# A change to a kernel

A Trainium2 kernel in raw Bass. Each change is traced through the code before it is run; then its result is given, and at the end why.

## The inputs

From the reference program:

~~~python
D_MODEL = 2048
BATCH = 1
SEQ = 256
DEPTH = 1
DEC_BATCH = 8
DEC_SEQ = 4
PAST_LEN = 2048
PAGE_SIZE = 128
BRANCH_W = D_MODEL // 2
N_BRANCH = 5
S5_GROUP = 16
S5_GROUPS = BRANCH_W // S5_GROUP
S5_STATE = 64
HG_HEADS = 8
HG_DK = BRANCH_W // HG_HEADS
HG_DV = BRANCH_W // HG_HEADS
GLA_HEADS = 4
GLA_KEY_W = BRANCH_W // 2
GLA_DK = GLA_KEY_W // GLA_HEADS
GLA_DV = BRANCH_W // GLA_HEADS
GLA_RANK = 16
GLA_GATE_TEMP = 16.0
LRU_BLOCKS = 8
LRU_BW = BRANCH_W // LRU_BLOCKS
CONV_W = 4
LRU_C = 8.0
N_MEM = 256
MEM_HEADS = 4
MEM_HD = BRANCH_W // MEM_HEADS
CHUNK = 64
EPS = 1e-6
IN_SPLITS = (
    ("a_x", BRANCH_W), ("a_g", BRANCH_W),
    ("b_q", BRANCH_W), ("b_f", BRANCH_W), ("b_i", BRANCH_W), ("b_g", BRANCH_W),
    ("c_q", GLA_KEY_W), ("c_k", GLA_KEY_W), ("c_v", BRANCH_W), ("c_r", GLA_RANK), ("c_g", BRANCH_W),
    ("d_x", BRANCH_W), ("d_g", BRANCH_W),
    ("e_q", BRANCH_W), ("e_g", BRANCH_W),
)
IN_WIDTH = sum(w for _, w in IN_SPLITS)
~~~

The reference program's inputs, by name, type and shape:

~~~text
x_prompt: float32 [1, 256, 2048]
x_sample: float32 [8, 4, 2048]
mem_prompt: float32 [1, 256, 2048]
state_s5_re: float32 [1, 8, 64, 64]
state_s5_im: float32 [1, 8, 64, 64]
state_hgrn: float32 [1, 8, 8, 128, 128]
state_gla: float32 [1, 8, 4, 128, 256]
state_rglru: float32 [1, 8, 1024]
state_conv: float32 [1, 8, 3, 1024]
cache_mem_k: float32 [1, 8, 256, 4, 256]
cache_mem_v: float32 [1, 8, 256, 4, 256]
norm_pre: float32 [1, 2048]
norm_post: float32 [1, 2048]
w_in: float32 [1, 2048, 13328]
s5_lam_re: float32 [1, 64, 64]
s5_lam_im: float32 [1, 64, 64]
s5_log_dt: float32 [1, 64]
s5_b_re: float32 [1, 64, 64, 16]
s5_b_im: float32 [1, 64, 64, 16]
s5_c_re: float32 [1, 64, 16, 64]
s5_c_im: float32 [1, 64, 16, 64]
s5_d: float32 [1, 1024]
s5_w_glu: float32 [1, 1024, 1024]
hg_lb_logits: float32 [1, 1024]
hg_norm: float32 [1, 128]
gla_w_up: float32 [1, 16, 512]
gla_b_up: float32 [1, 512]
gla_norm: float32 [1, 256]
conv_w: float32 [1, 4, 1024]
conv_b: float32 [1, 1024]
lru_w_r: float32 [1, 8, 128, 128]
lru_b_r: float32 [1, 1024]
lru_w_i: float32 [1, 8, 128, 128]
lru_b_i: float32 [1, 1024]
lru_lam: float32 [1, 1024]
mem_norm: float32 [1, 2048]
w_mem_k: float32 [1, 2048, 1024]
w_mem_v: float32 [1, 2048, 1024]
w_branch: float32 [1, 5, 1024, 2048]
w_merge: float32 [1, 2048, 10240]
w_out: float32 [1, 2048, 2048]
~~~

## The kernel

This version passes the check below. Parts that the changes do not touch are left out, as marked.

~~~python
from contextlib import ExitStack
import numpy as np
import concourse.bass as bass
from concourse import mybir
F32 = mybir.dt.float32
F32R = mybir.dt.float32r
ACT = mybir.ActivationFunctionType
ALU = mybir.AluOpType
AX = mybir.AxisListType
P = 128
D_MODEL = 2048
SEQ, NB, NT = 256, 8, 4
TS = NB * NT
T = SEQ + TS
KT = D_MODEL // P
W = D_MODEL // 2
WT = W // P
# ... lines 18 to 25 left out
N_SEQ = 1 + NB
# ... lines 27 to 33 left out
    _u += _n * _nu
    _b += _n * _nb
N_UNITS = _u
# ... lines 37 to 43 stand in the diff
DIAG, CROSS, FINAL = 7, 7, 8
class Chain:
    def __init__(self, eng, sem):
        self.eng, self.sem, self.base, self.k, self.i, self.per = eng, sem, 0, 0, None, 0
    def enter(self, i, per):
        self.base, self.k, self.i, self.per = self.base + self.k, 0, i, per
    def leave(self, n):
        assert self.k == self.per, f"a body has {self.k} links, {self.per} said"
        self.base, self.k, self.i = self.base + n * self.per, 0, None
    def link(self, ins):
        ins.then_inc(self.sem, 1)
        self.k += 1
        at = self.base + self.k
        self.eng.wait_ge(self.sem, at if self.i is None else self.i * self.per + at)
def build(nc, t):
    ctx = ExitStack()
    with ctx:
        def sb(name, shape, dt=F32, stack=ctx):
            return stack.enter_context(nc.sbuf_tensor(name, shape, dt))
        sems = {}
        def S(name):
            if name not in sems:
                sems[name] = ctx.enter_context(nc.semaphore(name))
            return sems[name]
        raw = sb("raw", [P, SLOTS, UK, P])
        w_hi = sb("w_hi", [P, SLOTS, UK, P], F32R)
# ... lines 70 to 77 stand in the diff
        levels = sb("levels", [P, 8, P])
        starts = sb("starts", [P, T])
# ... lines 80 to 82 left out
        in_seq = sb("in_seq", [TS, NB])
        norm_cols = sb("norm_cols", [P, 3, KT])
        zero = sb("zero", [P, 1])
        eps = sb("eps", [P, 1])
        half_pi = sb("half_pi", [P, 1])
# ... lines 88 to 169 left out
        a_st = ExitStack()
        a_p = sb("a_p", [P, 2, 32, 16], F32, a_st)
        a_q = sb("a_q", [P, 2, 32, 16], F32, a_st)
        a_bb = sb("a_bb", [P, 2, WT, 64], F32, a_st)
        a_last = sb("a_last", [P, 2, 32, N_SEQ], F32, a_st)
        a_mag = sb("a_mag", [P, 32], F32, a_st)
        a_inj = a_last[:, :, :, 1:N_SEQ]
        a_d = sb("a_d", [P, WT], F32, a_st)
        a_c = sb("a_c", [P, 2, 32, 16], F32, a_st)
        a_cs = sb("a_cs", [P, 2, 32], F32, a_st)
        a_set_up = ExitStack()
        st_in = sb("st_in", [P, 3, 32], F32, a_set_up)
        ch_in = sb("ch_in", [P, 2, WT, 64], F32, a_set_up)
        ch_dt = sb("ch_dt", [P, WT], F32, a_set_up)[:]
        br_in = sb("br_in", [P, WT, 64], F32, a_set_up)
        bi_in = sb("bi_in", [P, WT, 64], F32, a_set_up)
        h0_in = sb("h0_in", [P, 2, 32, NB], F32, a_set_up)
        st_a, st_th, st_n, st_abs = (sb(f"st_{n}", [P, 32], F32, a_set_up)[:] for n in ("a", "th", "n", "abs"))
        st_tmp = sb("st_tmp", [P, 32, NB], F32, a_set_up)[:]
        ch_a, ch_th, ch_n, ch_mag, ch_sin, ch_cos, ch_abs = (
            sb(f"ch_{n}", [P, WT, 64], F32, a_set_up)[:] for n in ("a", "th", "n", "mag", "sin", "cos", "abs"))
        tab_t1 = sb("tab_t1", [P, 2, 32, 8], F32, a_set_up)
        tab_t2 = sb("tab_t2", [P, 2, 32, 8], F32, a_set_up)
        a_set_up.close()
        st_dt = st_in[:, 2]
# ... lines 195 to 207 stand in the diff
        ps = ctx.enter_context(nc.psum_tensor("ps", [P, 8, 512], F32))
        up = ps[:, 5:7].rearrange("p a c -> p (a c)")
# ... lines 210 to 212 left out
        merge_done = S("merge_done")
# ... lines 214 to 229 left out
        def _(sp):
# ... lines 231 to 237 left out
            with sp.Fori(1, N_UNITS // SLOTS) as i:
# ... lines 239 to 241 left out
        @block.gpsimd
        def _(pool):
# ... lines 244 to 249 stand in the diff
            pool.memset(zero[:], 0.0).then_inc(slots_freed, SLOTS)
            load(norm_cols[:], t["norms"], "norms_landed")
            link(pool.memset(ones[:], 1.0))
            link(pool.memset(eps[:], EPS))
            link(pool.memset(half_pi[:], float(np.pi / 2)))
# ... lines 255 to 278 left out
            pool.memset(zero[:], 0.0).then_inc(S("masks_ready"), 1)
            pool.wait_ge(S("mem_split"), 1)
            with pool.Fori(0, 4) as i:
# ... lines 282 to 285 left out
                wait_before_load("bank_free0", earlier("E", i, 4) + 1)
                wait_before_load("bank_free1", earlier("E", i, 5) + 1)
# ... lines 288 to 290 left out
            pool.wait_ge(merge_done, 16)
# ... lines 292 to 298 left out
            pool.wait_ge(S("d_lo"), WT)
# ... lines 300 to 302 left out
            pool.wait_ge(merge_done, 32)
# ... lines 304 to 306 left out
            with pool.Fori(1, 5) as n:
# ... lines 308 to 310 left out
                wait_before_load("g_stored", i * 32)
                load(g_S0[:], t["gla"][i], "g_S0_landed")
                wait_before_load("g_new", n)
# ... lines 314 to 316 left out
            pool.wait_ge(S("g_stored"), 4 * 32)
            pool.wait_ge(merge_done, 48)
            with pool.Fori(5, 13) as n:
                i = n - 5
                wait_before_load("g_stored", i * 32 + 4 * 32)
                load(g_S0[:, :, 0:P], t["hgrn"][i], "g_S0_landed")
                wait_before_load("g_new", n)
                load(t["out_hg_s"][i], g_S0[:, :, 0:P], "g_stored")
# ... lines 325 to 331 stand in the diff
            load(br_in[:], t["a_br"], "a_params")
            load(bi_in[:], t["a_bi"], "a_params")
# ... lines 334 to 339 stand in the diff
            pool.wait_ge(merge_done, 65)
            load(x_res[:], t["x"], "res_landed")
# ... lines 342 to 345 left out
        def _(act):
            def f(out, in_, func, sem, **kw):
                act.activation(out, in_, func, **kw).then_inc(sem if not isinstance(sem, str) else S(sem), 1)
            def split(stage, i, u0, n):
                for u in range(u0, u0 + n):
                    slot = u % SLOTS
                    nth = i * (UNITS[stage] // SLOTS) + ((UNIT0[stage] + u) // SLOTS + 1)
# ... lines 353 to 358 stand in the diff
                    for d in range(2):
                        gates_done(act, stage, i, half, d)
                        act.wait_ge(merge_done, i * 4 + (16 * m + 2 * half))
# ... lines 362 to 367 stand in the diff
                pair(3, 0, True)
                pair(3, 1, stage != "mA")
            def norm(n, x, sq_, pre, landed_at):
# ... lines 371 to 373 left out
                f(sd[:, 0:n], ps[:, 2, 0:n], ACT.Sqrt, pre + "_sd", scale=1.0 / D_MODEL, bias=eps[:])
# ... lines 375 to 383 left out
            with act.Fori(0, 4) as i:
                for b in range(8):
# ... lines 386 to 389 left out
                    wait_block(act, "E", i, b, 2 * b + 1)
# ... lines 391 to 401 left out
                    if b == 5:
                        act.wait_ge(S("e_max"), i + 1)
                        for tt in range(2):
                            f(prob[:, tt], ps[:, 3, tt * N_MEM:(tt + 1) * N_MEM], ACT.Exp, "e_exp",
                              bias=mx[:, tt:tt + 1], accum_out=rs[:, tt:tt + 1])
                        f(prob[0:TS, 2], ps[0:TS, 5, 0:N_MEM], ACT.Exp, "e_exp",
                          bias=mx[0:TS, 2:3], accum_out=rs[0:TS, 2:3])
# ... lines 409 to 411 left out
                f(pT[:, :, 0:SEQ], ps[:, 2].rearrange("p (a t) -> p a t", a=2), ACT.Copy, "e_pT")
                f(pT[:, :, SEQ:T], ps[:, 4, 0:2 * TS].rearrange("p (a t) -> p a t", a=2), ACT.Copy, "e_pT")
                act.wait_ge(S("e_out"), i + 1)
                f(br_hi[:, bass.ds(i * 2, 2), :], e_out[:], ACT.Copy, "e_hi", scale=0.5)
            merge("mE", 0)
            act.wait_ge(merge_done, 16)
            act.wait_ge(S("d_abs_lam"), 1)
            f(d_sp[:, 0], d_sp[:, 1], ACT.Exp, "d_exp_lam", scale=-1.0)
# ... lines 420 to 426 stand in the diff
                wait_block(act, "D", i, 1, 3)
                f(d_th[:], ps[:, 1, 0:T], ACT.Tanh, "d_th", scale=0.5)
                split("D", i, 6, 2)
                act.wait_ge(S("d_gates"), i + 1)
                act.wait_ge(S("d_halved"), 1)
                f(d_r[:], ps[:, 2, 0:T], ACT.Tanh, "d_r", scale=0.5, bias=d_sp[:, 5, bass.ds(i, 1)])
                f(d_i[:], ps[:, 3, 0:T], ACT.Tanh, "d_i", scale=0.5, bias=d_sp[:, 6, bass.ds(i, 1)])
# ... lines 434 to 441 left out
            def waits(i, nv):
                heads, v0 = heads_before(i, nv)
                def w(name, per=1, k=1):
                    act.wait_ge(S("g_" + name), heads * per + k)
                def wv(name, k):
                    act.wait_ge(S("g_" + name), v0 + k)
                return w, wv
            def split_values(i, nv):
                w, _ = waits(i, nv)
                w("vt")
                for tt in range(2):
                    f(g_vT[:, tt, 0:nv * P], ps[:, 2 + tt, 0:nv * P], ACT.Copy, "g_vT")
                f(g_vT[0:TS, 2, 0:nv * P], ps[0:TS, 4, 0:nv * P], ACT.Copy, "g_vT")
            def distances(i, nv):
                w, _ = waits(i, nv)
# ... lines 457 to 462 stand in the diff
                w("kt")
                f(g_kT[:, 0:2], ps[:, 5, 0:2 * P].rearrange("p (a b) -> p a b", a=2), ACT.Copy, "g_kT")
                f(g_kT[0:TS, 2], ps[0:TS, 5, 2 * P:3 * P], ACT.Copy, "g_kT")
                f(g_att[:, 1], ps[:, 6, 0:P], ACT.Copy, "g_cross_out")
                w("o")
# ... lines 468 to 473 stand in the diff
                w("ln_ms")
                f(g_t[:, 3], g_t[:, 2], ACT.Exp, "g_rstd", scale=-0.5)
                for v in range(nv):
                    wv("out", v + 1)
                    f(br_hi[:, bass.ds(i * nv + v, 1), :], g_o[:, v:v + 1], ACT.Copy, "g_hi")
            act.wait_ge(merge_done, 32)
# ... lines 480 to 482 left out
            f(g_lb[:, 2], g_lb[:, 1], ACT.Exp, "lb_exp")
            with act.Fori(0, 4) as i:
                for b in range(6):
                    if b == 4:
                        split_values(i, 2)
                        distances(i, 2)
                    split("C", i, 4 + 2 * b, 2)
# ... lines 490 to 498 stand in the diff
                        act.wait_ge(S("c_z"), i + 1)
                        bias = g_cols[:, bass.ds(i + 4, 1)]
                        f(g_t[:, 0], ps[:, 7, 0:T], ACT.Abs, "c_abs", bias=bias)
                        f(g_t[:, 2], ps[:, 7, 0:T], ACT.Identity, "c_zb", bias=bias)
                        act.wait_ge(S("c_abs"), i + 1)
                        f(g_t[:, 1], g_t[:, 0], ACT.Exp, "c_w", scale=-1.0)
                        act.wait_ge(S("c_w"), i + 1)
                        f(g_t[:, 3], g_t[:, 1], ACT.Ln, "c_l1", bias=1.0)
                    elif b < 4:
                        f(g_v[:, b - 2], src, ACT.Copy, bank_free[b % 2])
                    else:
                        f(g_e[:, b - 4], src, ACT.Exp, "g_ge", scale=-1.0)
                mix(i, 2)
            merge("mC", 2)
            act.wait_ge(merge_done, 48)
            with act.Fori(0, 8) as i:
                for b in range(4):
                    split("B", i, 4 + 2 * b, 2)
# ... lines 517 to 525 stand in the diff
                        f(g_t[:, 1], g_t[:, 0], ACT.Exp, "b_w", scale=-1.0)
                        act.wait_ge(S("b_w"), i + 1)
                        f(g_t[:, 3], g_t[:, 1], ACT.Ln, "b_l1", bias=1.0)
                    elif b == 1:
                        f(g_q[:], src, ACT.Copy, bank_free[1])
                        act.wait_ge(S("b_kz"), i + 1)
                        f(g_k[:], g_k[:], ACT.Exp, "b_kexp")
                        f(g_t[:, 1], g_t[:, 0], ACT.Exp, "b_em")
                        act.wait_ge(S("b_mixed"), i + 1)
                        f(g_t[:, 3], g_t[:, 1], ACT.Ln, "b_ln")
                    elif b == 2:
                        f(g_v[:, 0], src, ACT.Copy, bank_free[0])
                    else:
                        f(g_e[:, 0], src, ACT.Exp, "g_ge", scale=-1.0)
                split_values(i, 1)
                distances(i, 1)
# ... lines 542 to 568 stand in the diff
                    for j in range(2):
                        f(a_r[:, j], starts[:], ACT.Copy, "a_r", scale=a_mag[:, bass.ds(i * 4 + (2 * pr + j), 1)])
                act.wait_ge(S("a_inner"), i + 1)
                f(a_th, a_gs[:], ACT.Tanh, "a_tanh", scale=float(np.sqrt(2 / np.pi)))
                act.wait_ge(S("a_z2"), i + 1)
                f(z_hi[:, bass.ds(i, 1), :], a_th.unsqueeze(1), ACT.Copy, "a_z_hi", scale=0.5)
            with act.Fori(0, 2) as i:
                split("glu", i, 0, 4)
# ... lines 577 to 583 left out
            act.wait_ge(merge_done, 80)
# ... lines 585 to 600 left out
        def _(dve):
            ch = Chain(dve, S("dve_steps"))
            link = ch.link
            def sg(ins, name):
                ins.then_inc(S(name) if isinstance(name, str) else name, 1)
            def mul(out, a, b):
                return dve.tensor_tensor(out, a, b, ALU.mult)
            def add(out, a, b):
                return dve.tensor_tensor(out, a, b, ALU.add)
            def sub(out, a, b):
                return dve.tensor_tensor(out, a, b, ALU.subtract)
            def ts(out, a, s1, s2, op0, op1=ALU.bypass):
                return dve.tensor_scalar(out, a, s1, s2, op0, op1)
            def stt(out, a, s, b, op0, op1):
                return dve.scalar_tensor_tensor(out=out, in0=a, scalar=s, in1=b, op0=op0, op1=op1)
            def split(stage, i, u0, n):
                for u in range(u0, u0 + n):
                    slot = u % SLOTS
                    dve.wait_ge(hi_ready, at(stage, i, u) + 1)
                    sg(sub(w_lo[:, slot], raw[:, slot], w_hi[:, slot].bitcast(F32)), lo_ready)
            def low(dst, src, scale, high):
                return stt(dst, src, scale, high.bitcast(F32), ALU.mult, ALU.subtract)
            def merge(stage, m):
                def pair(i, half, ahead):
                    split(stage, i, 4 + 6 * half, 2)
                    for d in range(2):
                        if ahead:
                            split(stage, i, 6 + 6 * half + 2 * d, 2)
                        nth = 2 * half + d
                        dve.wait_ge(slots_freed, at(stage, i, 4 + 6 * half + d) + (1 + SLOTS))
                        wait_taken(dve, stage, i, nth)
                        sg(stt(half_out[:], gate_t[:, d], 1.0, ps[:, 2 + d, 0:T], ALU.add, ALU.mult), "weighed")
                        dve.wait_ge(S("weighed"), i * 4 + (16 * m + nth + 1))
                        dst, src = acc[:, bass.ds(i * 4 + nth, 1), :], half_out[:].unsqueeze(1)
                        if m == 0:
                            ins = ts(dst, src, 0.5, None, ALU.mult)
                        else:
# ... lines 638 to 643 stand in the diff
                pair(3, 0, True)
                pair(3, 1, stage != "mA")
            def norm(n, x, sq_, pre, gains):
# ... lines 647 to 649 left out
                link(dve.reciprocal(rstd[:, 0:n], sd[:, 0:n]))
# ... lines 651 to 661 left out
            with dve.Fori(0, 4) as i:
# ... lines 663 to 681 left out
                wait_taken(dve, "E", i, 6)
                wait_taken(dve, "E", i, 7)
# ... lines 684 to 708 left out
            with dve.Fori(0, WT) as i:
                ch.enter(i, LINKS["D"])
                split("D", i, 4, 2)
                wait_taken(dve, "D", i, 0)
                link(dve.tensor_copy(d_xs[:, :, 0:3], d_cbuf[:, bass.ds(i, 1)].rearrange("p a b c -> p (a b) c")))
                xp, xs = xc[:, 0:SEQ], by_seq(xc)
                for j in range(4):
                    w = d_cols[:, j, bass.ds(i, 1)]
                    if j == 0:
                        bias = d_cols[:, 4, bass.ds(i, 1)]
# ... lines 719 to 762 left out
            def mix(stage, i, nv):
                heads, v0 = heads_before(i, nv)
                def w(name, per=1, k=1):
                    dve.wait_ge(S("g_" + name), heads * per + k)
                def wv(name, k):
                    dve.wait_ge(S("g_" + name), v0 + k)
# ... lines 769 to 868 left out
            with dve.Fori(0, 8) as i:
# ... lines 870 to 874 left out
                sg(ts(g_t[:, 0], g_g[:], -1.0, 40.0, ALU.mult, ALU.min), "b_kz")
                bound, rest = g_lb[:, 0, bass.ds(i, 1)], g_lb[:, 1, bass.ds(i, 1)]
                dve.wait_ge(S("b_em"), i + 1)
                sg(ts(g_t[:, 1], g_t[:, 1], bound, rest, ALU.mult, ALU.add), "b_mixed")
                link(ts(g_k[:], g_k[:], rest, None, ALU.mult))
                dve.wait_ge(S("b_ln"), i + 1)
                link(add(g_g[:], g_g[:], g_t[:, 3]))
# ... lines 882 to 953 stand in the diff
                for k in range(2):
# ... lines 955 to 979 stand in the diff
                    sg(mul(a_t2[:], x, sin), "a_x_used")
                    dve.wait_ge(S("a_x_used"), i * 2 + (pr + 1))
                    dve.wait_ge(S("a_y_part"), i * 2 + pr)
                    link(add(a_m[:, 0], a_t1[:, 0], a_t2[:, 1]))
                    link(sub(a_m[:, 1], a_t1[:, 1], a_t2[:, 0]))
                    for k in range(2):
                        first = a_m[:, k, :, SEQ:T].rearrange("p j (b t) -> p j b t", t=NT)[:, :, :, 0]
                        link(add(first, first, a_inj[:, k, bass.ds(i * 4 + 2 * pr, 2), :]))
                    dve.wait_ge(S("a_r"), i * 4 + (2 * pr + 2))
                    for k in range(2):
                        sg(dve.tensor_tensor_scan(a_g[:, k].rearrange("p j t -> p (j t)"), a_r[:].rearrange("p j t -> p (j t)"),
# ... lines 991 to 997 stand in the diff
                    tiles = bass.ds(i * 4 + 2 * pr, 2)
                    link(dve.tensor_copy(a_last[:, :, tiles, 0:1], a_m[:, :, :, SEQ - 1:SEQ]))
                    for k in range(2):
                        link(ts(a_last[:, k, tiles, 1:N_SEQ],
                                a_m[:, k, :, SEQ:T].rearrange("p j (b t) -> p j b t", t=NT)[:, :, :, NT - 1], 1.0, None, ALU.mult))
                dve.wait_ge(S("a_y_part"), i * 2 + 2)
                link(stt(a_y[:], a_ud[:], a_d[:, bass.ds(i, 1)], ps[:, 6, 0:T], ALU.mult, ALU.add))
# ... lines 1005 to 1033 left out
        def _(pe):
            def mm(out, a, b, start=True, stop=True):
                return pe.matmul(out, a, b, start=start, stop=stop)
            def sg(ins, name):
                ins.then_inc(S(name) if isinstance(name, str) else name, 1)
            def project(stage, i, b, u0, n_units, x_hi, x_lo, n, bank=None):
                if bank is None:
                    bank = b % 2
                    pe.wait_ge(bank_free[bank], earlier(stage, i, b))
                for u in range(n_units):
                    slot = (u0 + u) % SLOTS
                    pe.wait_ge(lo_ready, at(stage, i, u0 + u) + 1)
                    for k in range(UK):
                        kt = u * UK + k
                        first, last = kt == 0, kt == n_units * UK - 1
                        mm(ps[:, bank, 0:n], w_hi[:, slot, k], x_hi[:, kt], first, False)
                        mm(ps[:, bank, 0:n], w_lo[:, slot, k], x_hi[:, kt], False, False)
                        ins = mm(ps[:, bank, 0:n], w_hi[:, slot, k], x_lo[:, kt], False, last)
                    sg(ins, slots_freed)
            def merge(stage, m):
                def pair(i, half, ahead):
                    pe.wait_ge(merge_done, i * 4 + (16 * m + 2 * half))
                    for d in range(2):
                        project(stage, i, None, 4 + 6 * half + d, 1, br_hi, br_lo, T, bank=2 + d)
                    if ahead:
                        for d in range(2):
                            project(stage, i, 2 * half + 2 + d, 6 + 6 * half + 2 * d, 2, h_hi, h_lo, T)
# ... lines 1061 to 1076 left out
            with pe.Fori(0, 4) as i:
# ... lines 1078 to 1080 left out
                wait_taken(pe, "E", i, 3)
# ... lines 1082 to 1098 left out
                wait_taken(pe, "E", i, 5)
# ... lines 1100 to 1136 left out
            pe.wait_ge(S("d_lo"), WT)
            merge("mD", 1)
            def mix(stage, i, nv, values, rest):
                heads, v0 = heads_before(i, nv)
                def w(name, per=1, k=1):
                    pe.wait_ge(S("g_" + name), heads * per + k)
                def wv(name, k):
                    pe.wait_ge(S("g_" + name), v0 + k)
# ... lines 1145 to 1151 stand in the diff
                    ins = pe.transpose(ps[0:TS, 4, v * P:(v + 1) * P], g_v[:, v, SEQ:T], ident[:])
                sg(ins, "g_vt")
                for b in range(values + 1, rest + 1):
                    project(stage, i, b, 2 * b, 2, h_hi, h_lo, T)
# ... lines 1156 to 1202 left out
            for n, part in enumerate((h_hi, h_lo)):
                for k in range(KT):
                    ins = mm(ps[0:GLA_RANK, 2, 0:T], g_wr[:, k], part[:, k].bitcast(F32), n + k == 0, n == 1 and k == KT - 1)
            sg(ins, "c_rT_raw")
# ... lines 1207 to 1213 stand in the diff
            merge("mC", 2)
            with pe.Fori(0, 8) as i:
                mix("B", i, 1, 2, 4)
# ... lines 1217 to 1223 stand in the diff
                def inputs(pr):
                    pe.wait_ge(S("a_x_used"), i * 2 + pr)
                    for k in range(2):
                        for j in range(2):
                            lhsT = a_B[:, k, 2 * (2 * pr + j):2 * (2 * pr + j) + 2, :].rearrange("p g s -> p (g s)")
                            ins = mm(ps[:, 2 + 2 * k + j, 0:T], lhsT, a_ud[:])
                    sg(ins, "a_x")
                def outputs(pr):
                    pe.wait_ge(S("a_H"), i * 2 + (pr + 1))
                    for k in range(2):
                        for j in range(2):
                            ins = mm(ps[:, 6, 0:T], a_C[:, k, 2 * pr + j], a_m[:, k, j],
# ... lines 1236 to 1241 stand in the diff
                outputs(1)
            pe.wait_ge(S("a_z_lo"), WT)
            with pe.Fori(0, 2) as i:
                for b in range(4):
                    pe.wait_ge(S("glu_th"), i * 4 + max(b - 1, 0))
                    project("glu", i, None, b, 1, z_hi, z_lo, T, bank=2 + b % 2)
            pe.wait_ge(S("glu_lo"), WT)
# ... lines 1249 to 1261 left out
def tiles(a):
# ... lines 1263 to 1342 left out
    return tuple(np.ascontiguousarray(a) for a in result)
~~~

## The check

Each version is built for the chip and then run in the instruction-level simulator with its race detector on. The run must end, and the outputs must be finite and agree with the reference within bounds. A version can fail by a data race, a semaphore race, a deadlock, NaN or inf, wrong values, a read of memory that it has not written, or a refusal by the build. The simulator fills memory that was never written with NaN and refuses most reads of bytes that still belong to an earlier tile.

## Change 1, to the kernel above

~~~diff
--- before.py
+++ after.py
@@ -37,7 +37,7 @@
 UNIT0["glu"] += 4
 N_BLOCKS = {name: nb for name, _, _, nb in STAGES}
 HALVES = [64, 32, 16, 8, 4, 2, 1]
-LINKS = {"E": 5, "D": 19, "C": 14, "B": 13, "A": 46}
+LINKS = {"E": 5, "D": 19, "C": 14, "B": 13, "P": 9, "A": 24}
 ROUND = 12582912.0
 TWO_PI = (6.28125, 0.0019350051879882812, 3.0199159819567e-07)
 PI_IN = 3.1415925
@@ -70,8 +70,12 @@
         w_lo = sb("w_lo", [P, SLOTS, UK, P], F32R)
         h_hi = sb("h_hi", [P, KT, T], F32R)
         h_lo = sb("h_lo", [P, KT, T], F32R)
-        br_hi = sb("br_hi", [P, WT, T], F32R)
-        br_lo = sb("br_lo", [P, WT, T], F32R)
+        br_st = ExitStack()
+        br_hi = sb("br_hi", [P, WT, T], F32R, br_st)
+        br_lo = sb("br_lo", [P, WT, T], F32R, br_st)
+        br_st.close()
+        spare = sb("spare", [P, WT * T])
+        a_P = sb("a_P", [P, 2, 2, 2, T])
         acc = sb("acc", [P, KT, T])
         ident = sb("ident", [P, P])
         ones = sb("ones", [P, P])
@@ -195,13 +199,14 @@
         z_hi = sb("z_hi", [P, WT, T], F32R, a_st)
         z_lo = sb("z_lo", [P, WT, T], F32R, a_st)
         zg = sb("zg", [P, WT, T], F32, a_st)
-        a_P = sb("a_P", [P, 2, 2, T], F32, a_st)
         a_t1 = sb("a_t1", [P, 2, 2, T], F32, a_st)
         a_t2 = sb("a_t2", [P, 2, 2, T], F32, a_st)
         a_m = sb("a_m", [P, 2, 2, T], F32, a_st)
         a_g = sb("a_g", [P, 2, 2, T], F32, a_st)
         a_r = sb("a_r", [P, 2, T], F32, a_st)
         a_B = sb("a_B", [P, 2, 8, 64], F32, a_st)
+        rot_1, rot_2 = (spare[:, n * 512:(n + 1) * 512].rearrange("p (k q r) -> p k q r", k=2, q=16) for n in range(2))
+        p_tile, q_tile = (spare[:, n * 128:(n + 1) * 128].rearrange("p (k j r) -> p k j r", k=2, j=4) for n in (8, 9))
         a_C = levels[:].rearrange("p (k j) s -> p k j s", k=2)
         a_y, a_ud, a_gs, a_gate, a_th = rstd, half_out, sd, chunks, gate_t[:, 0]
         a_st.close()
@@ -244,6 +249,10 @@
             link = Chain(pool, S("pool_steps")).link
             def load(dst, src, name):
                 pool.dma_start(dst, src).then_inc(S(name), 16)
+            def tt(op, out, a, b):
+                return pool.tensor_tensor(out, a, b, op)
+            def ts(out, a, s1, s2, op0, op1=ALU.bypass):
+                return pool.tensor_scalar(out, a, s1, s2, op0, op1)
             def wait_before_load(sem, count):
                 pool.wait_ge(slots_freed, 1)
                 pool.wait_ge(S(sem), count)
@@ -325,7 +334,7 @@
                 wait_before_load("g_Sp", n)
                 load(t["out_hg_p"][i], g_Sp[:, 0:P], "g_stored")
             pool.wait_ge(S("g_stored"), 12 * 32)
-            pool.wait_ge(merge_done, 64)
+            pool.wait_ge(S("g_lo"), 16)
             load(st_in[:], t["a_state"], "a_params")
             load(ch_in[:], t["a_chan"], "a_params")
             load(ch_dt, t["a_chan_dt"], "a_params")
@@ -334,6 +343,96 @@
             load(h0_in[:], t["a_h0"], "a_params")
             load(a_d[:], t["a_d"], "a_params")
             load(a_c[:], t["a_c"], "a_params")
+            pool.wait_ge(S("a_params"), 16 * 8)
+            pool.wait_ge(S("a_dt"), 2)
+            for lr, li, dt, a, th, n, turns in ((st_in[:, 0], st_in[:, 1], st_dt, st_a, st_th, st_n, st_abs),
+                                                (ch_in[:, 0], ch_in[:, 1], ch_dt.unsqueeze(2).to_broadcast([P, WT, 64]),
+                                                 ch_a, ch_th, ch_n, ch_abs)):
+                link(tt(ALU.mult, a, lr, dt))
+                link(tt(ALU.mult, th, li, dt))
+                link(ts(n, th, float(1 / (2 * np.pi)), ROUND, ALU.mult, ALU.add))
+                link(ts(n, n, -ROUND, None, ALU.add))
+                for part in TWO_PI:
+                    link(ts(turns, n, -part, None, ALU.mult))
+                    link(tt(ALU.add, th, th, turns))
+                ts(th, th, -PI_IN, PI_IN, ALU.max, ALU.min).then_inc(S("a_theta"), 1)
+            pool.wait_ge(S("a_trig"), 8)
+            lr, li = ch_in[:, 0], ch_in[:, 1]
+            link(tt(ALU.mult, ch_cos, ch_cos, ch_mag))
+            link(tt(ALU.mult, ch_sin, ch_sin, ch_mag))
+            link(ts(ch_cos, ch_cos, -1.0, None, ALU.add))
+            link(tt(ALU.mult, ch_a, lr, lr))
+            link(tt(ALU.mult, ch_n, li, li))
+            tt(ALU.add, ch_a, ch_a, ch_n).then_inc(S("a_square"), 1)
+            pool.wait_ge(S("a_inverse"), 1)
+            link(tt(ALU.mult, ch_th, ch_cos, lr))
+            link(tt(ALU.mult, ch_n, ch_sin, li))
+            link(tt(ALU.add, ch_th, ch_th, ch_n))
+            link(tt(ALU.mult, ch_th, ch_th, ch_a))
+            link(tt(ALU.mult, ch_abs, ch_sin, lr))
+            link(tt(ALU.mult, ch_n, ch_cos, li))
+            link(tt(ALU.subtract, ch_abs, ch_abs, ch_n))
+            link(tt(ALU.mult, ch_abs, ch_abs, ch_a))
+            link(tt(ALU.mult, ch_mag, ch_th, br_in[:]))
+            link(tt(ALU.mult, ch_n, ch_abs, bi_in[:]))
+            link(tt(ALU.subtract, a_bb[:, 0], ch_mag, ch_n))
+            link(tt(ALU.mult, ch_mag, ch_th, bi_in[:]))
+            link(tt(ALU.mult, ch_n, ch_abs, br_in[:]))
+            link(tt(ALU.add, a_bb[:, 1], ch_mag, ch_n))
+            link(tt(ALU.mult, st_a, a_mag[:], a_cs[:, 0]))
+            link(tt(ALU.mult, st_n, a_mag[:], a_cs[:, 1]))
+            ar, ai = (x.unsqueeze(2).to_broadcast([P, 32, NB]) for x in (st_a, st_n))
+            link(tt(ALU.mult, a_inj[:, 0], h0_in[:, 0], ar))
+            link(tt(ALU.mult, st_tmp, h0_in[:, 1], ai))
+            link(tt(ALU.subtract, a_inj[:, 0], a_inj[:, 0], st_tmp))
+            link(tt(ALU.mult, a_inj[:, 1], h0_in[:, 1], ar))
+            link(tt(ALU.mult, st_tmp, h0_in[:, 0], ai))
+            link(tt(ALU.add, a_inj[:, 1], a_inj[:, 1], st_tmp))
+            link(ts(a_c[:, 1], a_c[:, 1], -1.0, None, ALU.mult))
+            for table in (a_p, a_q):
+                link(pool.memset(table[:, 0, :, 0:1], 1.0))
+                link(pool.memset(table[:, 1, :, 0:1], 0.0))
+                for m in (1, 2, 4, 8):
+                    old = table[:, :, :, 0:m]
+                    new = table[:, :, :, m:2 * m]
+                    c, s = (a_cs[:, k].unsqueeze(1).unsqueeze(3).to_broadcast([P, 2, 32, m]) for k in range(2))
+                    t1, t2 = tab_t1[:, :, :, 0:m], tab_t2[:, :, :, 0:m]
+                    link(tt(ALU.mult, t1, old, c))
+                    link(tt(ALU.mult, t2, old, s))
+                    link(tt(ALU.subtract, new[:, 0], t1[:, 0], t2[:, 1]))
+                    link(tt(ALU.add, new[:, 1], t1[:, 1], t2[:, 0]))
+                    link(tt(ALU.mult, st_a, a_cs[:, 0], a_cs[:, 0]))
+                    link(tt(ALU.mult, st_n, a_cs[:, 1], a_cs[:, 1]))
+                    link(tt(ALU.mult, a_cs[:, 1], a_cs[:, 0], a_cs[:, 1]))
+                    link(ts(a_cs[:, 1], a_cs[:, 1], 2.0, None, ALU.mult))
+                    link(tt(ALU.subtract, a_cs[:, 0], st_a, st_n))
+            pool.memset(zero[:], 0.0).then_inc(S("a_set_up"), 1)
+            pool.wait_ge(S("a_set_up"), 1)
+            pool.memset(zero[:], 0.0).then_inc(S("a_P_used"), 2)
+            pool.wait_ge(merge_done, 64)
+            pool_ch = Chain(pool, S("a_P_steps"))
+            with pool.Fori(0, WT) as i:
+                pool_ch.enter(i, LINKS["P"])
+                tiles = bass.ds(i * 4, 4)
+                pool.tensor_copy(p_tile, a_p[:, :, tiles, :])
+                pool_ch.link(pool.tensor_copy(q_tile, a_q[:, :, tiles, :]))
+                for pr in range(2):
+                    pool.wait_ge(S("a_P_used"), i * 2 + (pr + 1))
+                    for j in range(2):
+                        n = 2 * pr + j
+                        p = p_tile[:, :, n].unsqueeze(2).to_broadcast([P, 2, 16, 16])
+                        q = [q_tile[:, k, n].unsqueeze(1).unsqueeze(3).to_broadcast([P, 2, 16, 16]) for k in range(2)]
+                        row = lambda k: a_P[:, pr, k, j, 0:SEQ].rearrange("p (q r) -> p q r", q=16)
+                        tt(ALU.mult, rot_1, p, q[0])
+                        pool_ch.link(tt(ALU.mult, rot_2, p, q[1]))
+                        tt(ALU.subtract, row(0), rot_1[:, 0], rot_2[:, 1])
+                        pool_ch.link(tt(ALU.add, row(1), rot_1[:, 1], rot_2[:, 0]))
+                    for k in range(2):
+                        ins = tt(ALU.mult, a_P[:, pr, k, :, SEQ:T].rearrange("p j (b t) -> p j b t", t=NT),
+                                 a_P[:, pr, k, :, 0:NT].unsqueeze(2).to_broadcast([P, 2, NB, NT]),
+                                 ones[:, 0:2 * TS].rearrange("p (j b t) -> p j b t", j=2, t=NT))
+                    ins.then_inc(S("a_P_ready"), 1)
+            pool_ch.leave(WT)
             pool.wait_ge(S("a_z_lo"), WT)
             load(t["out_s5"], a_last[:], "a_stored")
             pool.wait_ge(S("a_stored"), 16)
@@ -353,6 +452,21 @@
                     act.wait_ge(landed[slot], nth * 16)
                     act.wait_ge(slots_freed, at(stage, i, u) + 1)
                     f(w_hi[:, slot], raw[:, slot], ACT.Copy, hi_ready)
+            def time_steps():
+                act.wait_ge(S("a_params"), 16 * 8)
+                f(st_dt, st_dt, ACT.Exp, "a_dt")
+                f(ch_dt, ch_dt, ACT.Exp, "a_dt")
+            def decays_and_rotations():
+                act.wait_ge(S("a_theta"), 2)
+                f(a_mag[:], st_a, ACT.Exp, "a_trig")
+                f(a_cs[:, 1], st_th, ACT.Sin, "a_trig")
+                f(st_abs, st_th, ACT.Abs, "a_trig")
+                f(ch_mag, ch_a, ACT.Exp, "a_trig")
+                f(ch_sin, ch_th, ACT.Sin, "a_trig")
+                f(ch_abs, ch_th, ACT.Abs, "a_trig")
+                act.wait_ge(S("a_trig"), 6)
+                f(a_cs[:, 0], st_abs, ACT.Sin, "a_trig", scale=-1.0, bias=half_pi[:])
+                f(ch_cos, ch_abs, ACT.Sin, "a_trig", scale=-1.0, bias=half_pi[:])
             def merge(stage, m):
                 def pair(i, half, ahead):
                     split(stage, i, 4 + 6 * half, 2)
@@ -362,6 +476,14 @@
                         f(gate_t[:, d], ps[:, d, 0:T], ACT.Tanh, bank_free[d], scale=0.5)
                         if ahead:
                             split(stage, i, 6 + 6 * half + 2 * d, 2)
+                if stage == "mB":
+                    for n in range(2 * 4):
+                        pair(n // 2, n % 2, True)
+                        if n == 0:
+                            time_steps()
+                        elif n == 2:
+                            decays_and_rotations()
+                    return
                 with act.Fori(0, 3) as i:
                     pair(i, 0, True)
                     pair(i, 1, True)
@@ -420,7 +542,6 @@
             act.wait_ge(S("d_pad"), 1)
             with act.Fori(0, WT) as i:
                 wait_block(act, "D", i, 0, 1)
-                act.wait_ge(S("d_lo"), i)
                 f(d_xp[:, 3:3 + SEQ], ps[:, 0, 0:SEQ], ACT.Copy, "d_xp")
                 f(d_xs[:, :, 3:3 + NT], ps[:, 0, SEQ:T].rearrange("p (b t) -> p b t", t=NT), ACT.Copy, bank_free[0])
                 split("D", i, 4, 2)
@@ -457,6 +578,7 @@
                 w("D")
                 f(g_X[:, 0:5, 0:SEQ], g_X[:, 0:5, 0:SEQ], ACT.Exp, "g_E")
                 f(g_X[:, 5:9, :], g_X[:, 5:9, :], ACT.Exp, "g_E")
+                w("new", 1, 0)
                 f(g_eb[:], by_seq(g_b)[:, :, NT - 1], ACT.Exp, "g_E")
             def mix(i, nv):
                 w, wv = waits(i, nv)
@@ -468,6 +590,7 @@
                 for v in range(nv):
                     f(g_o2[:, v], ps[:, 2 + v, 0:T], ACT.Square, "g_sq")
                 w("Sp_raw")
+                w("stored", 32, 0)
                 f(g_Sp[:, 0:nv * P], ps[:, 4, 0:nv * P], ACT.Copy, "g_Sp")
                 w("ssq")
                 f(g_t[:, 2], ps[:, 7, 0:T], ACT.Ln, "g_ln_ms", scale=1.0 / (nv * P), bias=eps[:])
@@ -490,9 +613,6 @@
                     wait_block(act, "C", i, b, 2 * b + 1)
                     src = ps[:, b % 2, 0:T]
                     if b == 0:
-                        act.wait_ge(S("g_lo"), i * 2)
-                        act.wait_ge(S("g_new"), i)
-                        act.wait_ge(S("g_stored"), i * 32)
                         f(g_q[:], src, ACT.Copy, bank_free[0], scale=P ** -0.5)
                     elif b == 1:
                         f(g_k[:], src, ACT.Copy, bank_free[1])
@@ -517,9 +637,6 @@
                     wait_block(act, "B", i, b, 2 * b + 1)
                     src = ps[:, b % 2, 0:T]
                     if b == 0:
-                        act.wait_ge(S("g_lo"), i + 8)
-                        act.wait_ge(S("g_new"), i + 4)
-                        act.wait_ge(S("g_stored"), i * 32 + 4 * 32)
                         f(g_t[:, 2], src, ACT.Copy, "b_zb")
                         f(g_t[:, 0], src, ACT.Abs, bank_free[0])
                         wait_taken(act, "B", i, 0)
@@ -542,27 +659,14 @@
                 mix(i, 1)
             merge("mB", 3)
             act.wait_ge(merge_done, 64)
-            act.wait_ge(S("a_params"), 16 * 8)
-            f(st_dt, st_dt, ACT.Exp, "a_dt")
-            f(ch_dt, ch_dt, ACT.Exp, "a_dt")
-            act.wait_ge(S("a_theta"), 2)
-            f(a_mag[:], st_a, ACT.Exp, "a_trig")
-            f(a_cs[:, 1], st_th, ACT.Sin, "a_trig")
-            f(st_abs, st_th, ACT.Abs, "a_trig")
-            f(ch_mag, ch_a, ACT.Exp, "a_trig")
-            f(ch_sin, ch_th, ACT.Sin, "a_trig")
-            f(ch_abs, ch_th, ACT.Abs, "a_trig")
-            act.wait_ge(S("a_trig"), 6)
-            f(a_cs[:, 0], st_abs, ACT.Sin, "a_trig", scale=-1.0, bias=half_pi[:])
-            f(ch_cos, ch_abs, ACT.Sin, "a_trig", scale=-1.0, bias=half_pi[:])
             act.wait_ge(S("a_set_up"), 1)
             with act.Fori(0, WT) as i:
                 split("A", i, 4, 2)
                 wait_block(act, "A", i, 0, 1)
-                act.wait_ge(S("a_z_lo"), i)
                 f(a_ud[:], ps[:, 0, 0:T], ACT.Copy, bank_free[0])
                 split("A", i, 6, 2)
                 wait_block(act, "A", i, 1, 3)
+                act.wait_ge(S("a_z_lo"), i)
                 f(a_th, ps[:, 1, 0:T], ACT.Tanh, "a_gate_th", scale=0.5)
                 for pr in range(2):
                     act.wait_ge(S("a_scanned"), i * 4 + 2 * pr)
@@ -638,6 +742,13 @@
                             ins = stt(dst, src, 0.5, dst, ALU.mult, ALU.add)
                         sg(ins, merge_done)
                         dve.wait_ge(merge_done, i * 4 + (16 * m + nth + 1))
+                if stage == "mB":
+                    for n in range(2 * 4):
+                        pair(n // 2, n % 2, True)
+                        if n == 4:
+                            dve.wait_ge(S("a_square"), 1)
+                            sg(dve.reciprocal(ch_a, ch_a), "a_inverse")
+                    return
                 with dve.Fori(0, 3) as i:
                     pair(i, 0, True)
                     pair(i, 1, True)
@@ -882,72 +993,9 @@
                 mix("B", i, 1)
             ch.leave(8)
             merge("mB", 3)
-            dve.wait_ge(S("a_params"), 16 * 8)
-            dve.wait_ge(S("a_dt"), 2)
-            for lr, li, dt, a, th, n in ((st_in[:, 0], st_in[:, 1], st_dt, st_a, st_th, st_n),
-                                         (ch_in[:, 0], ch_in[:, 1], ch_dt.unsqueeze(2).to_broadcast([P, WT, 64]),
-                                          ch_a, ch_th, ch_n)):
-                link(mul(a, lr, dt))
-                link(mul(th, li, dt))
-                link(ts(n, th, float(1 / (2 * np.pi)), ROUND, ALU.mult, ALU.add))
-                link(ts(n, n, -ROUND, None, ALU.add))
-                for part in TWO_PI:
-                    link(stt(th, n, -part, th, ALU.mult, ALU.add))
-                sg(ts(th, th, -PI_IN, PI_IN, ALU.max, ALU.min), "a_theta")
-            dve.wait_ge(S("a_trig"), 8)
-            lr, li = ch_in[:, 0], ch_in[:, 1]
-            link(mul(ch_cos, ch_cos, ch_mag))
-            link(mul(ch_sin, ch_sin, ch_mag))
-            link(ts(ch_cos, ch_cos, -1.0, None, ALU.add))
-            link(mul(ch_a, lr, lr))
-            link(mul(ch_n, li, li))
-            link(add(ch_a, ch_a, ch_n))
-            link(dve.reciprocal(ch_a, ch_a))
-            link(mul(ch_th, ch_cos, lr))
-            link(mul(ch_n, ch_sin, li))
-            link(add(ch_th, ch_th, ch_n))
-            link(mul(ch_th, ch_th, ch_a))
-            link(mul(ch_abs, ch_sin, lr))
-            link(mul(ch_n, ch_cos, li))
-            link(sub(ch_abs, ch_abs, ch_n))
-            link(mul(ch_abs, ch_abs, ch_a))
-            link(mul(ch_mag, ch_th, br_in[:]))
-            link(mul(ch_n, ch_abs, bi_in[:]))
-            link(sub(a_bb[:, 0], ch_mag, ch_n))
-            link(mul(ch_mag, ch_th, bi_in[:]))
-            link(mul(ch_n, ch_abs, br_in[:]))
-            link(add(a_bb[:, 1], ch_mag, ch_n))
-            link(mul(st_a, a_mag[:], a_cs[:, 0]))
-            link(mul(st_n, a_mag[:], a_cs[:, 1]))
-            ar, ai = (x.unsqueeze(2).to_broadcast([P, 32, NB]) for x in (st_a, st_n))
-            link(mul(a_inj[:, 0], h0_in[:, 0], ar))
-            link(mul(st_tmp, h0_in[:, 1], ai))
-            link(sub(a_inj[:, 0], a_inj[:, 0], st_tmp))
-            link(mul(a_inj[:, 1], h0_in[:, 1], ar))
-            link(mul(st_tmp, h0_in[:, 0], ai))
-            link(add(a_inj[:, 1], a_inj[:, 1], st_tmp))
-            link(ts(a_c[:, 1], a_c[:, 1], -1.0, None, ALU.mult))
-            for table in (a_p, a_q):
-                link(dve.memset(table[:, 0, :, 0:1], 1.0))
-                link(dve.memset(table[:, 1, :, 0:1], 0.0))
-                for m in (1, 2, 4, 8):
-                    old = table[:, :, :, 0:m]
-                    new = table[:, :, :, m:2 * m]
-                    c, s = (a_cs[:, k].unsqueeze(1).unsqueeze(3).to_broadcast([P, 2, 32, m]) for k in range(2))
-                    t1, t2 = tab_t1[:, :, :, 0:m], tab_t2[:, :, :, 0:m]
-                    link(mul(t1, old, c))
-                    link(mul(t2, old, s))
-                    link(sub(new[:, 0], t1[:, 0], t2[:, 1]))
-                    link(add(new[:, 1], t1[:, 1], t2[:, 0]))
-                    link(mul(st_a, a_cs[:, 0], a_cs[:, 0]))
-                    link(mul(st_n, a_cs[:, 1], a_cs[:, 1]))
-                    link(stt(a_cs[:, 1], a_cs[:, 0], 2.0, a_cs[:, 1], ALU.mult, ALU.mult))
-                    link(sub(a_cs[:, 0], st_a, st_n))
-            sg(dve.memset(zero[:], 0.0), "a_set_up")
             dve.wait_ge(S("a_set_up"), 1)
             with dve.Fori(0, WT) as i:
                 ch.enter(i, LINKS["A"])
-                split("A", i, 4, 4)
                 for k in range(2):
                     sg(mul(a_B[:, k], a_bb[:, k, bass.ds(i, 1), :].to_broadcast([P, 8, 64]),
                            in_group[:].unsqueeze(2).to_broadcast([P, 8, 64])), "a_B")
@@ -955,25 +1003,12 @@
                     sg(mul(a_C[:, k].rearrange("p j (g o) -> p j g o", g=8),
                            a_c[:, k, bass.ds(i * 4, 4), :].unsqueeze(2).to_broadcast([P, 4, 8, 16]),
                            st_group[:].unsqueeze(3).to_broadcast([P, 4, 8, 16])), "a_C")
+                split("A", i, 4, 4)
                 dve.wait_ge(S("a_gate_th"), i + 1)
                 sg(stt(a_gate[:], a_th, 1.0, ps[:, 1, 0:T], ALU.add, ALU.mult), bank_free[1])
                 for pr in range(2):
-                    for j in range(2):
-                        tile = bass.ds(i * 4 + (2 * pr + j), 1)
-                        p = a_p[:, :, tile, :].to_broadcast([P, 2, 16, 16])
-                        q = [a_q[:, k, tile, :].rearrange("p a q -> p (a q)").unsqueeze(1).unsqueeze(3).to_broadcast([P, 2, 16, 16])
-                             for k in range(2)]
-                        t1, t2 = (x.rearrange("p a b t -> p (a b t)")[:, 0:512].rearrange(
-                            "p (a q r) -> p a q r", a=2, q=16) for x in (a_t1[:], a_t2[:]))
-                        link(mul(t1, p, q[0]))
-                        link(mul(t2, p, q[1]))
-                        row = lambda k: a_P[:, k, j, 0:SEQ].rearrange("p (q r) -> p q r", q=16)
-                        link(sub(row(0), t1[:, 0], t2[:, 1]))
-                        link(add(row(1), t1[:, 1], t2[:, 0]))
-                    for k in range(2):
-                        link(dve.tensor_copy(a_P[:, k, :, SEQ:T].rearrange("p j (b t) -> p j b t", t=NT),
-                                             a_P[:, k, :, 0:NT].unsqueeze(2).to_broadcast([P, 2, NB, NT])))
-                    cos, sin = (a_P[:, k].unsqueeze(1).to_broadcast([P, 2, 2, T]) for k in range(2))
+                    cos, sin = (a_P[:, pr, k].unsqueeze(1).to_broadcast([P, 2, 2, T]) for k in range(2))
+                    dve.wait_ge(S("a_P_ready"), i * 2 + (pr + 1))
                     dve.wait_ge(S("a_x"), i * 2 + (pr + 1))
                     x = ps[:, 2:6, 0:T].rearrange("p (k j) t -> p k j t", k=2)
                     link(mul(a_t1[:], x, cos))
@@ -991,7 +1026,8 @@
                                                   a_m[:, k].rearrange("p j t -> p (j t)"), 0.0, ALU.mult, ALU.add), "a_scanned")
                     dve.wait_ge(S("a_scanned"), i * 4 + (2 * pr + 2))
                     link(mul(a_t1[:], a_g[:], cos))
-                    link(mul(a_t2[:], a_g[:], sin))
+                    sg(mul(a_t2[:], a_g[:], sin), "a_P_used")
+                    dve.wait_ge(S("a_P_used"), i * 2 + (pr + 3))
                     link(sub(a_m[:, 0], a_t1[:, 0], a_t2[:, 1]))
                     sg(add(a_m[:, 1], a_t1[:, 1], a_t2[:, 0]), "a_H")
                     dve.wait_ge(S("a_H"), i * 2 + (pr + 1))
@@ -1145,7 +1181,9 @@
                 for b in range(2, values + 1):
                     project(stage, i, b, 2 * b, 2, h_hi, h_lo, T)
                 wait_taken(pe, stage, i, values)
-                wv("lo", 0)
+                wv("out", 0)
+                w("new", 1, 0)
+                w("Sp", 1, 0)
                 for v in range(nv):
                     for tt in range(2):
                         pe.transpose(ps[:, 2 + tt, v * P:(v + 1) * P], g_v[:, v, tt * P:(tt + 1) * P], ident[:])
@@ -1207,7 +1245,7 @@
             pe.wait_ge(S("c_rT"), 1)
             with pe.Fori(0, 4) as i:
                 pe.wait_ge(S("c_wu_landed"), i * 16 + 16)
-                pe.wait_ge(S("g_lo"), i * 2)
+                pe.wait_ge(S("g_out"), i * 2)
                 sg(mm(ps[:, 7, 0:T], g_wu[:], g_r[:]), "c_z")
                 mix("C", i, 2, 3, 6)
             pe.wait_ge(S("g_lo"), 8)
@@ -1217,7 +1255,6 @@
             pe.wait_ge(S("g_lo"), 16)
             merge("mB", 3)
             with pe.Fori(0, WT) as i:
-                project("A", i, 2, 4, 2, h_hi, h_lo, T)
                 wait_taken(pe, "A", i, 0)
                 pe.wait_ge(S("a_B"), i * 2 + 2)
                 pe.wait_ge(S("a_C"), i * 2 + 2)
@@ -1236,6 +1273,7 @@
                                      pr + k + j == 0, pr + k + j == 3)
                     sg(ins, "a_y_part")
                 inputs(0)
+                project("A", i, 2, 4, 2, h_hi, h_lo, T)
                 inputs(1)
                 project("A", i, 3, 6, 2, h_hi, h_lo, T)
                 outputs(0)
~~~

### Trace

1. The hunks, in order.
 - `LINKS`: "A" goes from 46 to 24, and "P" is new with 9.
 - `br_hi`/`br_lo` move to `br_st`, which is closed at once. `spare` and an enlarged `a_P` follow, and the old `a_P` leaves `a_st`. `rot_1`, `rot_2`, `p_tile` and `q_tile` are views of `spare`.
 - Pool gains `tt`/`ts`. Its parameter loads wait on `g_lo` 16 instead of `merge_done` 64. It takes over the S5 set-up and a loop that builds `a_P`.
 - ACT: time steps and rotations go inside merge mB, which is unrolled. Waits leave D, C and B, new ones enter `distances` and `mix`, and the `a_z_lo` wait moves down.
 - DVE: merge mB is unrolled with one reciprocal, the set-up is removed, `split("A")` moves below `a_B`/`a_C`, and rotation reads `a_P[:, pr]`.
 - PE: `g_lo` waits become `g_out`, `g_new` and `g_Sp`. `project("A", i, 2, ...)` moves after `inputs(0)`.

2. Layout. `br_hi` and `br_lo` are each 8*288 = 2304 words. `spare` is 2304 and `a_P` is 2*2*2*288 = 2304, so the two land on the old pair and `acc` does not move. Views: `rot_1` 0–511, `rot_2` 512–1023, `p_tile` 1024–1151, `q_tile` 1152–1279, all inside 2304. The shapes 2*16*16 = 512 and 2*4*16 = 128 agree. `a_st` only shrinks.

3. Can Pool write those bytes while mB still reads `br_hi`? `pool.wait_ge(merge_done, 64)` stands before the Pool loop. The 64th increment is DVE's, after it read the last product of br in PSUM. PE's remaining work ahead uses `h_hi`/`h_lo`. The set-up before that wait touches only `a_st` and `a_set_up` buffers and `zero`. Later br writes belong to glu, after all of A; DVE waits on `a_P_ready` for each half, so Pool has finished by then. The glu lines themselves are left out.

4. Link counts. "P": one for `q_tile`, and 2 pr * 2 j * 2 = 8, giving 9. "A": 46 less 2*(8+2) = 20 for the moved rotations, less 2 for `a_t2` now on `a_P_used`, giving 24. Both agree with `leave`.

5. `a_P_used`. Pool's memset adds 2. Trip 0 waits for 1 and 2, both met by it. Trip 1, pr 0 waits for 3, which is DVE's increment on `mul(a_t2[:], a_g[:], sin)` at trip 0, pr 0; its `cos` reader was linked before. Trip 7, pr 1 waits for 16, met by DVE's 14th. DVE's own wait `i * 2 + (pr + 3)` asks 3, 4, ..., 18. Could DVE's first increment meet Pool's wait for 1? No: DVE first needs `a_P_ready` 1, which follows that wait.

6. Unlinked Pool pairs: `tt(ALU.mult, rot_1, p, q[0])` carries no increment, only `rot_2` does. Does `row(0)` then read `rot_1` safely? The Trainium skill's TensorE page gives GPSIMD as strict FIFO per Q7 core, and the GPSIMD page warns that consecutive Pool instructions are no barrier between cores. Here each partition stays on its own core, and the second instruction completes only when all eight cores are done, so the link covers both. The same holds for `p_tile`, `row(0)` and the k = 0 multiply. A detector stricter than per-engine order would be the exposure.

7. Operands and arithmetic. Every Pool operand is in SBUF. `p` is [P,2,16] broadcast over q, and `q` is broadcast over k and r, as before. `ones[:, 0:64]` is 2*8*4 and holds 1.0, so the multiply is a copy. `turns = -part*n` and then an add replaces the fused form; the doubled sine product is multiplied and then scaled by 2. The same values result to rounding.

8. Early loads. Do `a_st` loads hit g buffers still in use? `g_lo` 16 is the last head's (4*2 + 8), after `g_hi`, and `g_stored` 384 covers all stores. The DVE lines of `mix` are left out; nothing printed reads g buffers after that.

9. Deadlock in mB. ACT after pair 0 waits for 8 loads (128), which do not depend on mB. Pool needs `a_dt` 2 and gives `a_theta` 2; ACT after pair 2 gives `a_trig` 8; Pool gives `a_square`; DVE after pair 4 gives `a_inverse`. ACT's pair 2 waits for nothing that stands behind DVE's wait for `a_square`, which comes only after pair 4. No cycle. The unrolled indices 0–3 with halves 0 and 1 repeat the old order, `ahead` included. Only Pool raises `a_set_up`, after a fully linked chain, and the A loops of ACT and DVE wait for it.

10. A loop on ACT: `a_ud` is now written without `a_z_lo`. At trip 1, have `inputs(1)` and the `a_y` product of trip 0 finished, with block 2 projected before `inputs(1)`? ACT at the end of trip 0 waits `a_inner` 1; the `a_y` stt is linked earlier on DVE and itself waits `a_y_part` 2, which PE raises after `inputs(1)`. `a_th` still has `a_z_lo`. Closed by `act.wait_ge(S("a_inner"), i + 1)`, provided its increment stands after the stt in the unprinted lines.

11. A loop on PE and DVE: `inputs(0)` needs `a_B` and `a_C`, which now precede DVE's `split`. DVE's split of units 6 and 7 needs ACT's `split("A", i, 6, 2)`, after `a_ud` only. Hence `project("A", i, 2)` cannot starve. Unit order is unchanged, so `slots_freed` counts hold. Bank 0 is refilled after `wait_taken(pe, "A", i, 0)`.

12. C and B. Block 0's waits go; ACT at the end of a head has waited `g_out`, so DVE's gated output is done before `g_q`, `g_t` and `g_e` are rewritten. `g_eb` gains `g_new` at `heads`, `g_Sp` gains `g_stored` at heads*32. Pool waits that full count before issuing the next head's stores, so no later DMA fills it. PE transposes into banks 2–4 wait `g_out`, `g_new` and `g_Sp`; at C head 1 that is 2, 1, 1. The bank 7 `c_z` waits `g_out` 2i, after ACT's `Ln` read.

13. D loses `d_lo` before `d_xp`. At trip 1 ACT has passed `d_gates` 1, which comes after the convolution if the gates read its result. Lines 434–441 and 719–762, with the last readers of `d_xs` and `d_th`, are left out.

14. Forecast: no step ends in a failure. The riskiest new access is Pool writing `a_P` over `br_lo`, closed by `merge_done` 64 and `a_P_used`. The residual doubt is a race in unprinted D or `mix` lines.

Verdict before the run: it passes the check (chance of passing: 80 in 100).

### Result

The version passed the check.

## Why change 1 passed

A near version was refused by the build:

~~~text
ValueError: I-348: Engine Pool is invalid for TensorScalarPtr instruction. Must be DVE. A scalar_tensor_tensor runs only on the Vector engine (DVE), and the compiler refuses the program. Use nc.vector.scalar_tensor_tensor
  line 1359, in kernel: build(nc, t)
  line 245, in build: @block.gpsimd
  line 356, in _: link(stt(th, n, -part, th, ALU.mult, ALU.add))
  line 255, in stt: return pool.scalar_tensor_tensor(out=out, in0=a, scalar=s, in1=b, op0=op0, op1=op1)
~~~

From that version to this one (the hunks that bear on the fault; 17 others are left out):

~~~diff
--- before.py
+++ after.py
@@ -38,5 +38,5 @@
 N_BLOCKS = {name: nb for name, _, _, nb in STAGES}
 HALVES = [64, 32, 16, 8, 4, 2, 1]
-LINKS = {"E": 5, "D": 19, "C": 14, "B": 13, "P": 9, "A": 46}
+LINKS = {"E": 5, "D": 19, "C": 14, "B": 13, "P": 9, "A": 24}
 ROUND = 12582912.0
 TWO_PI = (6.28125, 0.0019350051879882812, 3.0199159819567e-07)
@@ -252,6 +254,4 @@
             def ts(out, a, s1, s2, op0, op1=ALU.bypass):
                 return pool.tensor_scalar(out, a, s1, s2, op0, op1)
-            def stt(out, a, s, b, op0, op1):
-                return pool.scalar_tensor_tensor(out=out, in0=a, scalar=s, in1=b, op0=op0, op1=op1)
             def wait_before_load(sem, count):
                 pool.wait_ge(slots_freed, 1)
@@ -346,7 +346,7 @@
             pool.wait_ge(S("a_params"), 16 * 8)
             pool.wait_ge(S("a_dt"), 2)
-            for lr, li, dt, a, th, n in ((st_in[:, 0], st_in[:, 1], st_dt, st_a, st_th, st_n),
-                                         (ch_in[:, 0], ch_in[:, 1], ch_dt.unsqueeze(2).to_broadcast([P, WT, 64]),
-                                          ch_a, ch_th, ch_n)):
+            for lr, li, dt, a, th, n, turns in ((st_in[:, 0], st_in[:, 1], st_dt, st_a, st_th, st_n, st_abs),
+                                                (ch_in[:, 0], ch_in[:, 1], ch_dt.unsqueeze(2).to_broadcast([P, WT, 64]),
+                                                 ch_a, ch_th, ch_n, ch_abs)):
                 link(tt(ALU.mult, a, lr, dt))
                 link(tt(ALU.mult, th, li, dt))
@@ -354,5 +354,6 @@
                 link(ts(n, n, -ROUND, None, ALU.add))
                 for part in TWO_PI:
-                    link(stt(th, n, -part, th, ALU.mult, ALU.add))
+                    link(ts(turns, n, -part, None, ALU.mult))
+                    link(tt(ALU.add, th, th, turns))
                 ts(th, th, -PI_IN, PI_IN, ALU.max, ALU.min).then_inc(S("a_theta"), 1)
             pool.wait_ge(S("a_trig"), 8)
@@ -403,9 +404,10 @@
                     link(tt(ALU.mult, st_a, a_cs[:, 0], a_cs[:, 0]))
                     link(tt(ALU.mult, st_n, a_cs[:, 1], a_cs[:, 1]))
-                    link(stt(a_cs[:, 1], a_cs[:, 0], 2.0, a_cs[:, 1], ALU.mult, ALU.mult))
+                    link(tt(ALU.mult, a_cs[:, 1], a_cs[:, 0], a_cs[:, 1]))
+                    link(ts(a_cs[:, 1], a_cs[:, 1], 2.0, None, ALU.mult))
                     link(tt(ALU.subtract, a_cs[:, 0], st_a, st_n))
             pool.memset(zero[:], 0.0).then_inc(S("a_set_up"), 1)
+            pool.wait_ge(S("a_set_up"), 1)
             pool.memset(zero[:], 0.0).then_inc(S("a_P_used"), 2)
-            pool.wait_ge(S("a_set_up"), 1)
             pool.wait_ge(merge_done, 64)
             pool_ch = Chain(pool, S("a_P_steps"))
~~~

The likeliest place to break was moving the S5 set-up from DVE to Pool, because its fused steps used `scalar_tensor_tensor`. The near version kept them, as `link(stt(th, n, -part, th, ALU.mult, ALU.add))`, through a Pool helper calling `pool.scalar_tensor_tensor`. Its message names that line and states the deciding rule: the instruction runs only on DVE. The kernel before change 1 issued the same step through `dve`, which protected it.

This version has no such helper. `link(ts(turns, n, -part, None, ALU.mult))` and `link(tt(ALU.add, th, th, turns))` replace it, and the doubled sine becomes a `tt` multiply and a `ts` by 2.0. The scratch `turns` is `st_abs` or `ch_abs`. ACT first writes both after `act.wait_ge(S("a_theta"), 2)`, and Pool next writes `ch_abs` after `a_trig` 8, so no clash arises.

The near version also still had `"A": 46`; its DVE loop is not printed here, so whether `leave` would have asserted next is open. That is not run: the refusal came earlier, in the Pool block. Here 46 - 20 - 2 = 24 agrees.

For ordering, `pool.wait_ge(merge_done, 64)` keeps Pool off the shared bytes while mB reads `br_hi` and `br_lo`.

On a chip. No chip run of this version is shown, and a pass in the simulator leaves that open.

The trace in hindsight. The forecast was right. Steps 3, 5 and 9 carried it: the overlay ordering, the `a_P_used` counts (trip 7 needs 16, DVE's 14th plus 2; DVE's last wait is 18) and the cycle-free handshake in mB. Step 7 came nearest the near version's fault: it described the split multiply and add but tested only that operands are in SBUF, not which instructions Pool accepts. Steps 3, 8, 10 and 13 leaned on left-out lines for glu, the DVE mix, `a_inner` and D. The pass settles those doubts, and the detector doubt in step 6, for the simulator only.

To carry over. When set-up code moves from the Vector engine to Pool, check each instruction kind, not just its operands, against what Pool accepts. A `scalar_tensor_tensor` must be split or stay on the Vector engine; where the split needs scratch, as `turns` here, the scratch's other users must be ordered.
